# A change to a kernel

A Trainium2 kernel in raw Bass. Each change is traced through the code before it is run; then its result is given, and at the end why.

## The inputs

From the reference program:

~~~python
D_MODEL = 2048
BATCH = 1
SEQ = 256
DEPTH = 1
GRID_W = 64
CTX_LEN = 256
F32 = jnp.float32
HY_WIDTH = D_MODEL
HY_ORDER = 2
HY_SHORT = 3
HY_BANDS = 16
HY_EMB = 2 * HY_BANDS + 1
HY_FFN = 64
HY_MIN_DECAY = math.log(1e-2) / 1.5
HY_MAX_DECAY = math.log(1e-2) / 0.3
SSD_INNER = 2 * D_MODEL
SSD_HEAD_DIM = 64
SSD_HEADS = SSD_INNER // SSD_HEAD_DIM
SSD_STATE = 128
SSD_GROUPS = 8
SSD_HPG = SSD_HEADS // SSD_GROUPS
SSD_CONV = 3
SSD_CHUNK = 128
SSD_CONV_DIM = SSD_INNER + 2 * SSD_GROUPS * SSD_STATE
OFF_X = HY_ORDER * HY_WIDTH + HY_WIDTH
OFF_B = OFF_X + SSD_INNER
OFF_C = OFF_B + SSD_GROUPS * SSD_STATE
OFF_DT = OFF_C + SSD_GROUPS * SSD_STATE
OFF_Z = OFF_DT + 2 * SSD_HEADS
OFF_GATE = OFF_Z + SSD_INNER
N_COLS = OFF_GATE + 2 * D_MODEL
PEER_HEADS = 8
PEER_NKEYS = 128
PEER_EXPERTS = PEER_NKEYS * PEER_NKEYS
PEER_TOPK = 16
PEER_DKEY = 256
PEER_BLOCK = 128
DEEPNORM_ALPHA = (2.0 * DEPTH) ** 0.25
DEEPNORM_BETA = (8.0 * DEPTH) ** -0.25
~~~

The reference program's inputs, by name, type and shape:

~~~text
x: float32 [1, 256, 2048]
c: float32 [1, 2048]
ctx: float32 [1, 256, 2048]
c_ctx: float32 [2048]
ada_w: float32 [1, 2048, 12288]
ada_b: float32 [1, 12288]
w_in: float32 [1, 2048, 20608]
hy_conv_w: float32 [1, 3, 6144]
hy_conv_b: float32 [1, 6144]
hy_ffn_w1: float32 [1, 33, 64]
hy_ffn_b1: float32 [1, 64]
hy_freq1: float32 [1, 64]
hy_ffn_w2: float32 [1, 64, 64]
hy_ffn_b2: float32 [1, 64]
hy_freq2: float32 [1, 64]
hy_ffn_w3: float32 [1, 64, 4096]
hy_skip: float32 [1, 2, 2048]
ssd_conv_w: float32 [1, 3, 6144]
ssd_conv_b: float32 [1, 6144]
ssd_a_log: float32 [1, 2, 64]
ssd_dt_bias: float32 [1, 2, 64]
ssd_d: float32 [1, 2, 64]
ssd_norm_w: float32 [1, 4096]
w_branch_hy: float32 [1, 2048, 2048]
w_branch_ssd: float32 [1, 4096, 2048]
w_out: float32 [1, 2048, 2048]
ln1_g: float32 [1, 2048]
ln1_b: float32 [1, 2048]
peer_wq: float32 [1, 2048, 2048]
peer_subkeys: float32 [1, 8, 2, 128, 128]
peer_u: float32 [1, 16384, 2048]
peer_v: float32 [1, 16384, 2048]
ln2_g: float32 [1, 2048]
ln2_b: float32 [1, 2048]
~~~

## The kernel

This version passes the check below. Parts that the changes do not touch are left out, as marked.

~~~python
from contextlib import ExitStack
import numpy as np
import concourse.bass as bass
from concourse import mybir
ALU = mybir.AluOpType
ACT = mybir.ActivationFunctionType
# ... lines 7 to 12 stand in the diff
TT = T // P
KT = D // P
GROUPS = 8
HPG = 8
# ... lines 17 to 21 left out
HALF = P // 2
# ... lines 23 to 25 left out
PH, NKEY, TOPK = 8, 128, 16
ALPHA = 2.0 ** 0.25
RING = 4
# ... lines 29 to 38 left out
SQ_TILES = 16
# ... lines 40 to 43 left out
START_OUT = START_D + N_D
N_OUT = TT * SQ_TILES
START_Q = START_OUT + N_OUT
OUT_EARLY = 8
OUT_ORDER = [4 * n + 2 * half + kq for half in range(2) for n in range(NCHUNK) for kq in range(2)] + list(range(SQ_TILES))
# ... lines 49 to 51 left out
class Count:
    def __init__(self, sem):
        self.sem, self.base, self.k, self.per, self.it = sem, 0, 0, 0, None
    def enter(self, it, per, start=0):
        self.base += self.k - start * per
        self.k, self.it, self.per = 0, it, per
    def leave(self, trips):
        assert self.k == self.per, (self.sem, self.k)
        self.base += trips * self.per
        self.k, self.it = 0, None
    def now(self):
        return self.base + self.k if self.it is None else self.it * self.per + (self.base + self.k)
    def inc(self, ins):
        ins.then_inc(self.sem, 1)
        self.k += 1
        return self.now()
# ... lines 68 to 74 left out
def await_tile(pe, m, start, k, per=0, it=None):
    slot = (start + k) % RING
    full = 16 * ((start + k) // RING + 1)
# ... lines 78 to 89 left out
def block_a(nc, m, d):
    with ExitStack() as ctx:
        def sb(name, shape, dt=F32):
            return ctx.enter_context(nc.sbuf_tensor(name, shape, dt))
        m.spent = []
        def sem(name):
            handle = ctx.enter_context(nc.semaphore(name))
            m.spent.append(handle.num)
            return handle
        ps = m.ps
# ... lines 100 to 119 left out
        sel2 = sb("sel2", [P, 2])
# ... lines 121 to 166 left out
        with nc.Block() as block:
            @block.sync
            def _(sp):
# ... lines 170 to 184 left out
                for s in range(1, SLOTS):
# ... lines 186 to 188 left out
                    if s % 2 and s < SLOTS - 1:
                        part = s // 2
                        of = slice(5 * part, (5, 10, KT)[part])
# ... lines 192 to 212 left out
            def _(act):
# ... lines 214 to 242 left out
                def x_deviation(n):
                    act.wait_ge(x_varied, n + 1)
                    of = slice(TT * n, TT * n + TT)
# ... lines 246 to 265 left out
            def _(v):
# ... lines 267 to 279 left out
                def normalise_x(n):
                    rows = range(TT * n, TT * n + TT)
                    of = slice(TT * n, TT * n + TT)
# ... lines 283 to 358 left out
            def _(pe):
# ... lines 360 to 370 left out
                def filter_rows(s):
# ... lines 372 to 377 left out
                    for t in range(TT):
                        rows = slice(64 * t, 64 * t + 64)
# ... lines 380 to 390 left out
                def transpose(k):
                    for t in range(2 * TT):
                        mm = nc.tensor.transpose(ps[:, bank_of(k), t * P:(t + 1) * P], xin[:, t, k * P:(k + 1) * P], m.ident[:])
                    mm.then_inc(x_tr, 1)
# ... lines 395 to 458 left out
def block_b(nc, m, d):
    with ExitStack() as ctx:
        def sb(name, shape, dt=F32):
            return ctx.enter_context(nc.sbuf_tensor(name, shape, dt))
        m.spent_by_b = []
        def sem(name):
            handle = ctx.enter_context(nc.semaphore(name))
            m.spent_by_b.append(handle.num)
            return handle
        ps = m.ps
# ... lines 469 to 492 left out
        rows = sb("rows", [P, 2, HPG, 3 * P])
# ... lines 494 to 496 left out
        wend, after, ones_t = (chain[:, T * n:T * n + T] for n in range(12, 15))
# ... lines 498 to 554 left out
        with nc.Block() as block:
# ... lines 556 to 588 left out
            def _(pool):
                def add_gate_halves():
# ... lines 591 to 593 left out
                    half = KT // 2
# ... lines 595 to 623 left out
            def _(act):
# ... lines 625 to 656 left out
                def group(g, last):
# ... lines 658 to 696 left out
                    def squares():
# ... lines 698 to 740 left out
            def _(v):
                c = Count(st)
                def side_taps(g, ci, k, view, n):
                    src = ps[:, k % 4, 0:n * T].rearrange("p (s t) -> p s t", t=T)
# ... lines 745 to 790 left out
                for dst, lo in ((cum, 0), (after, T)):
                    for t in range(TT):
                        at, src = dst[:, t * P:(t + 1) * P], du[:, lo + t * P:lo + (t + 1) * P]
# ... lines 794 to 1037 left out
def gate_halves(m):
    spare = m.mT[:, :, T:2 * T]
    half = KT // 2
# ... lines 1041 to 1045 left out
def gate_products(nc, pe, m, c, k, which, done=True):
# ... lines 1047 to 1083 left out
def input_halves(m):
    y, spare = m.yhy, m.mT[:, :, T:2 * T]
    return [(y[:, lo:lo + 4, 0:P], y[:, KT // 2 + lo:KT // 2 + lo + 4, 0:P], y[:, lo:lo + 4, P:T], y[:, KT // 2 + lo:KT // 2 + lo + 4, P:T],
             spare[:, lo:lo + 4, 0:P], spare[:, KT // 2 + lo:KT // 2 + lo + 4, 0:P], spare[:, lo:lo + 4, P:T]) for lo in (0, 4)]
def block_c(nc, m, d):
    with ExitStack() as ctx:
        def sb(name, shape, dt=F32):
            return ctx.enter_context(nc.sbuf_tensor(name, shape, dt))
        def sem(name):
            return ctx.enter_context(nc.semaphore(name))
        ps = m.ps
# ... lines 1095 to 1135 left out
        with nc.Block() as block:
# ... lines 1137 to 1220 left out
            def _(v):
# ... lines 1222 to 1256 left out
                def chunk(c, final):
# ... lines 1258 to 1306 left out
                    for t in range(TT):
                        v.wait_ge(open_v, 4 * c + 3 + t)
                        half = wide[:, t, :].rearrange("p (g i n) -> p g i n", g=2, n=P)
                        if t == 0:
                            half = half[:, :, :, ::-1]
# ... lines 1312 to 1322 left out
            def _(pe):
                def chunk(c, last):
# ... lines 1325 to 1327 left out
                    def turn(first, t, bank):
                        for i in range(CT):
                            rows = u[:, i // 2, first + i % 2, P:T] if t else ur[:, i // 2, first + i % 2, :]
                            mm = nc.tensor.transpose(ps[:, bank, i * P:(i + 1) * P], rows, m.ident[:])
                        mm.then_inc(tr, 1)
                    def transform():
                        for b in range(2):
                            nc.tensor.matmul(ps[:, 4 + b, :], fwd[:, b, :], eo[:, b, :], start=True, stop=True)
                        for b in range(2):
                            half = slice(b * HALF, (b + 1) * HALF)
# ... lines 1338 to 1370 left out
                    for b in range(2):
                        for i in range(CT):
                            of = slice(i * P, (i + 1) * P)
# ... lines 1374 to 1388 left out
        mm = nc.tensor.matmul(m.ps[:, bank, :], m.mT[:, k, t * P:(t + 1) * P], m.ring[:, slot, kk * CH:(kk + 1) * CH],
                              start=(k == 0), stop=(k == KT - 1))
    mm.then_inc(m.w_used, 1)
def block_d(nc, m, d):
    with ExitStack() as ctx:
        def sb(name, shape, dt=F32):
            return ctx.enter_context(nc.sbuf_tensor(name, shape, dt))
        def sem(name):
            return ctx.enter_context(nc.semaphore(name))
        ps = m.ps
# ... lines 1399 to 1402 left out
        copied = sem("mod_copied")
# ... lines 1404 to 1410 left out
        gated = sem("outputs_gated")
# ... lines 1412 to 1414 left out
        TILES = (HALF_HY, HALF_SS)
# ... lines 1416 to 1424 left out
        def stationaries(ss, i):
            half = TILES[ss]
# ... lines 1427 to 1432 left out
        with nc.Block() as block:
# ... lines 1434 to 1479 left out
            def _(v):
# ... lines 1481 to 1493 left out
                def add_scan_halves(n):
                    def rows(g, t):
                        return yss[:, g, :].rearrange("p (k t) -> p k t", t=T)[:, :, t * P:(t + 1) * P]
                    of = slice(4 * n, 4 * n + 4)
# ... lines 1498 to 1537 left out
                done = 2
                for g in range(4):
# ... lines 1540 to 1549 left out
                    done = end + 1
# ... lines 1551 to 1620 left out
def block_ef(nc, m, d):
    with ExitStack() as ctx:
        def sb(name, shape, dt=F32):
            return ctx.enter_context(nc.sbuf_tensor(name, shape, dt))
        def sem(name):
            return ctx.enter_context(nc.semaphore(name))
        ps = m.ps
        UNITS = TT * PH
        NB = 4
        HB = 2 * PH
        PAIRS_OF = PH * TOPK
        ROWS = UNITS * TOPK
        HALF_D = D // 2
# ... lines 1634 to 1640 left out
        N_HOME = len(homes)
# ... lines 1642 to 1648 left out
        spare = m.mT[:, :, 0:T]
        q, qT = spare[:, 0:8, :], spare[:, 8:10, :]
        qst = sb("q_stats", [P, UNITS, 6])
        qmv = sb("q_mv", [P, UNITS, 2])
        qvar = sb("q_var", [P, UNITS])
        qr = sb("q_rstd", [P, UNITS])
        qtmp = sb("q_tmp", [P, UNITS])
        keys = sb("keys", [P, HB, NKEY])
        scores = sb("scores", [P, UNITS * 2, NKEY])
# ... lines 1658 to 1664 stand in the diff
        best = sb("best", [P, 2, TOPK])
        bidx = sb("best_index", [P, 2, TOPK], U32)
        top = sb("top", [P, TOPK])
        pos = sb("top_position", [P, TOPK], U32)
        bidxf = sb("best_index_f", [P, 2, TOPK])
        rank = sb("rank", [P, 2, TOPK], U32)
        rankf = sb("rank_f", [P, 2, TOPK])
        arg = sb("softmax_arg", [P, TOPK])
        ex = sb("softmax_exp", [P, TOPK])
        ssum = sb("softmax_sum", [P, 1])
        idle = sb("idle", [P, 16])
# ... lines 1676 to 1683 stand in the diff
            (m.u_rows[:].rearrange("p s n -> p (s n)"), m.mT[:].rearrange("p a b -> p (a b)")))]
        v_tile = m.yhy[:].rearrange("p a b -> p (a b)").rearrange("p (s n) -> p s n", n=HALF_D)
# ... lines 1686 to 1699 stand in the diff
        st = sem("e_dve_step")
        mix_r = sem("mix_read")
        mix_v = sem("mix_gated")
# ... lines 1703 to 1714 left out
        q_tr = sem("queries_transposed")
# ... lines 1716 to 1721 left out
        home_in = [sem(f"query_weights_home_{n}_loaded") for n in range(N_HOME)]
        home_used = sem("query_weight_homes_used")
        idx_v = sem("indices_ready")
# ... lines 1725 to 1730 left out
        diag_v = sem("pe_dots_taken")
        gel_a = sem("gelu_done")
# ... lines 1733 to 1739 stand in the diff
        acc_v = sem("v_rows_added")
        vt_in = [sem(f"v_tile_{n}_loaded") for n in range(NVT)]
# ... lines 1742 to 1747 left out
        out_st = sem("out_stored")
        PAIRS = [(0, 0), (1, 0), (0, 1), (1, 1), (2, 0), (2, 1), (3, 0), (3, 1)]
# ... lines 1750 to 1755 stand in the diff
            return j + 1 - min((j + 1) // 4, N_PE)
        N_DVE = dve_rows(ROWS - 1)
# ... lines 1758 to 1764 left out
        V_BY_PE = [k for k in range(ROWS - 4 * V_LAST, ROWS) if (k % 4 < 2 if k < ROWS - 2 * V_LAST else k % 2 == 0)]
        def v_pair(k):
            m = k - (ROWS - 2 * V_LAST)
            if m < 0:
                return PAIRS_OF * (k % TT) + k // TT
            return PAIRS_OF * (m // V_LAST) + PAIRS_OF - V_LAST + m % V_LAST
        def v_tile_of(k):
            return v_pair(k) // PAIRS_OF
        def v_by_pe(k):
            return sum(i <= k for i in V_BY_PE)
        def v_by_dve(k):
# ... lines 1776 to 1785 stand in the diff
        for c, u in ((2, 0), (3, 2)):
            at = [(u, 1), (u, 2), (u, 3), (u + 1, 0), (u + 1, 1), (u + 1, 2), (u + 1, 3), (u + 1, 3)]
# ... lines 1788 to 1797 left out
        with nc.Block() as block:
            @block.sync
            def _(sp):
                for dst, src in ((sc2, d.mod_rows[2 * KT:3 * KT]), (sh2, d.mod_rows[KT:2 * KT])):
                    sp.dma_start(dst.rearrange("p (o n) -> p o n", o=1),
                                 src.rearrange("(o a) n -> o (a n)", o=1).unsqueeze(0).to_broadcast([P, 1, D])).then_inc(mods_in, 16)
                sp.dma_start(iota[:], d.iota).then_inc(small, 16)
# ... lines 1805 to 1807 left out
                for n in range(RING + OUT_EARLY, N_OUT + SQ_TILES - N_HOME):
                    sp.wait_ge(m.w_used, START_OUT + n - RING + 1)
                    src = d.w_out[OUT_ORDER[n]] if n < N_OUT else d.w_q[n - N_OUT + (N_HOME if n >= N_OUT + 4 else 0)]
                    sp.dma_start(m.ring[:, n % RING, :], src).then_inc(m.w_full[n % RING], 16)
                    if n == 26:
                        store_h(0)
                    if n == N_OUT:
                        sp.dma_start(keys[:].rearrange("p a b -> p (a b)"), d.keys.rearrange("p a b c -> p (a b c)")).then_inc(keys_in, 16)
                    if n == N_OUT + 3:
                        for k, home in enumerate(homes):
                            if k == 2:
# ... lines 1819 to 1828 stand in the diff
                    sp.dma_start(v_tile[:, i % NVT, :], d.v_dense[i]).then_inc(vt_in[i % NVT], 16)
                for k in range(2 * TT):
                    sp.wait_ge(out_v, k + 1)
                    t, part = k // 2, slice(k % 2 * HALF_D, (k % 2 + 1) * HALF_D)
# ... lines 1833 to 1835 left out
            def _(pool):
# ... lines 1837 to 1844 left out
                for j in range(ROWS):
                    if j % TOPK == 0:
                        pool.wait_ge(idx_v, j // TOPK + 1)
# ... lines 1848 to 1851 left out
                        pool.wait_ge(h2_v, j - SLOTS + 1)
                    pool.sem_inc(pool_step, 1)
# ... lines 1854 to 1862 stand in the diff
                        pool.wait_ge(acc_v, v_by_dve(k - NV))
                    pool.sem_inc(pool_step, 1)
                    nc.gpsimd.indirect_dma_start(
                        v_slot[k % NV], None, d.v_rest, bass.IndirectOffsetOnAxis(ap=eidx[:, v_pair(k):v_pair(k) + 1], axis=0)).then_inc(v_in[k % NV], 16)
            @block.scalar
            def _(act):
                roots = iter(range(1, 20))
                def root(dst, src):
                    n = next(roots)
                    act.wait_ge(var_v, n)
                    nc.scalar.activation(dst, src, ACT.Sqrt).then_inc(sd_a, 1)
                def of_tile(t):
# ... lines 1875 to 1885 left out
                def copy_queries(c, t):
                    if t == 0:
                        act.wait_ge(q_mm, c + 1)
                    elif c == 1:
                        act.wait_ge(home_used, 4)
                    else:
                        act.wait_ge(m.w_used, START_Q + 4 * c + 4 - (N_HOME if c else 0))
                    if c >= 2:
                        act.wait_ge(q_tr, 4)
                    n = 2 * ((2 * c + t) % 4)
                    nc.scalar.copy(q[:, n:n + 2, :], ps[:, 4 + t, :].rearrange("p (a b) -> p a b", b=T)).then_inc(q_a, 1)
                def copy_columns(n):
                    act.wait_ge(q_tr, n + 1)
                    if n:
                        act.wait_ge(sc_pe, n)
                    nc.scalar.copy(qT, ps[:, TURN_BANK if n else 2, :].rearrange("p (a b) -> p a b", b=T)).then_inc(qT_a, 1)
                def copy_scores(n):
                    c, t = PAIRS[n]
                    act.wait_ge(sc_pe, n + 1)
                    nc.scalar.copy(scores[:, HB * t + 4 * c:HB * t + 4 * c + 4, :],
                                   ps[:, SCORE_BANK if n else 3, :].rearrange("p (a b) -> p a b", b=NKEY)).then_inc(sc_a, 1)
                def exps():
                    nc.scalar.activation(ex[:], arg[:], ACT.Exp).then_inc(ex_a, 1)
                def gelu(u):
                    act.wait_ge(dot_v, dve_rows(TOPK * u + TOPK - 1))
                    act.wait_ge(diag_v, min(NB * u + NB, N_PE))
# ... lines 1912 to 1914 left out
                def copy_quarter(k, g):
                    act.wait_ge(turn_p, 4 * k + g + 1)
                    if k:
                        act.wait_ge(dot_p, k)
                    nc.scalar.copy(turned_rows[:, g, :], ps[:, g % 2, :]).then_inc(turn_a, 1)
# ... lines 1920 to 1932 stand in the diff
                of_tile(0)
                of_tile(0)
                columns_of(0, range(4))
                of_tile(1)
                of_tile(1)
# ... lines 1938 to 1947 left out
                for u in range(UNITS):
                    for h in range(NB):
                        k = NB * u + h
                        if h == 1 and u:
                            gelu(u - 1)
# ... lines 1953 to 1958 stand in the diff
                        if u in GROUPS_AT:
                            c = PAIRS[GROUPS_AT[u][-1]][0]
# ... lines 1961 to 1965 left out
                        done, new = turns_at(u, h - 1) if h else turns_at(u - 1, NB - 1)
                        if done is not None:
# ... lines 1968 to 1983 stand in the diff
                act.wait_ge(vt_used, HALF)
                act.dma_start(h_last, d.h_rows).then_inc(last_in, 16)
# ... lines 1986 to 1988 left out
                for n, k in enumerate(V_BY_PE):
                    if n >= 4:
                        act.wait_ge(rows_pe, n - 3)
                    nc.scalar.activation(diagonal[:, n % 4, :], m.ident[:], ACT.Copy, scale=gate[:, v_pair(k):v_pair(k) + 1]).then_inc(diag_a, 1)
# ... lines 1993 to 1995 left out
            def _(v):
# ... lines 1997 to 2003 left out
                def of_tile(t):
# ... lines 2005 to 2014 left out
                def mix(t, n):
                    cols = slice(n * CH, (n + 1) * CH)
                    v.wait_ge(m.w_used, START_OUT + (16 + 4 * n + 4 if t else OUT_EARLY + 2 * n + 2))
# ... lines 2018 to 2035 left out
                def normalise_queries(group, meanwhile=None):
                    each = [(2 * n + a, q[:, 2 * ((2 * PAIRS[n][0] + PAIRS[n][1]) % 4) + a, :]) for n in group for a in range(2)]
                    of = slice(2 * group[0], 2 * group[-1] + 2)
# ... lines 2039 to 2045 left out
                    nc.vector.tensor_scalar(qvar[:, of], qmv[:, of, 1], 1e-6, None, ALU.add).then_inc(var_v, 1)
# ... lines 2047 to 2070 left out
                def rank_pairs(unit):
# ... lines 2072 to 2087 left out
                    cs.inc(nc.vector.tensor_scalar(rank[:, 0, :], pos[:], 4, None, ALU.logical_shift_right))
                    n = cs.inc(nc.vector.tensor_scalar(rank[:, 1, :], pos[:], TOPK - 1, None, ALU.bitwise_and))
                    v.wait_ge(sel, n)
                    n = cs.inc(nc.vector.tensor_copy(rankf[:], rank[:]))
# ... lines 2092 to 2098 stand in the diff
                    v.wait_ge(sel, n)
                    n = cs.inc(nc.vector.tensor_reduce(key_idx[:, :, of_unit], hot[:], AX, ALU.add))
                    v.wait_ge(sel, n)
                    nc.vector.scalar_tensor_tensor(eidx[:, of_unit], key_idx[:, 0, of_unit], float(NKEY), key_idx[:, 1, of_unit],
                                                   ALU.mult, ALU.add).then_inc(idx_v, 1)
# ... lines 2104 to 2111 left out
                def coefficients(u):
                    of_unit = slice(TOPK * u, TOPK * u + TOPK)
                    v.wait_ge(gel_a, u + 1)
                    nc.vector.tensor_tensor(gate[:, of_unit], gate[:, of_unit], gel[:], ALU.mult).then_inc(co_v, 1)
                def dot_row(j):
                    u, t = j // TOPK, j // (ROWS // TT)
                    v.wait_ge(u_in[j % NU], 16 * (j // NU) + 16)
                    nc.vector.tensor_tensor_reduce(out=u_slot[j % NU], in0=u_slot[j % NU], in1=h2[:, t, :], scale=1.0, scalar=0.0,
                                                   op0=ALU.mult, op1=ALU.add, accum_out=dots[:, u % 2, j % TOPK:j % TOPK + 1]).then_inc(dot_v, 1)
                def take_diagonal(k):
                    j = 4 * k + 3
                    n = j % TOPK
                    v.wait_ge(dot_p, k + 1)
                    if k:
# ... lines 2126 to 2143 stand in the diff
                    nc.vector.tensor_tensor(h2[:, 1, :], h2[:, 1, :], sc2, ALU.mult).then_inc(h2_p, 1)
                    v.wait_ge(h2_p, 4)
                    nc.vector.tensor_tensor(h2[:, 1, :], h2[:, 1, :], sh2, ALU.add).then_inc(h2_p, 1)
                def add_row(k):
                    t = v_tile_of(k)
                    coefficient = gate[:, v_pair(k):v_pair(k) + 1]
                    v.wait_ge(v_in[k % NV], 16 * (k // NV) + 16)
                    if k < TT:
                        nc.vector.tensor_scalar(acc[:, t, :], v_slot[k % NV], coefficient, None, ALU.mult).then_inc(acc_v, 1)
# ... lines 2153 to 2182 left out
                def last_norm(t):
# ... lines 2184 to 2186 left out
                    v.wait_ge(st, c.now())
# ... lines 2188 to 2210 left out
                for u in range(UNITS):
                    if u in (1, 3, 5, 6):
                        v.wait_ge(sc_a, {1: 2, 3: 5, 5: 7, 6: 8}[u])
                    for h in range(NB):
# ... lines 2215 to 2226 left out
                                weigh(u + 1)
                        if h == 1:
                            if u:
# ... lines 2230 to 2240 stand in the diff
                    if k in EARLY_AT:
                        finish_early_columns(*EARLY_AT[k])
# ... lines 2243 to 2252 left out
            def _(pe):
# ... lines 2254 to 2269 left out
                def project_q(c, kq, t):
# ... lines 2271 to 2281 left out
                    else:
                        slot = await_tile(pe, m, START_Q, n + 4 if n < 0 else n + 4 - N_HOME)
# ... lines 2284 to 2288 left out
                    if t == TT - 1:
                        mm.then_inc(home_used if 0 <= n < N_HOME else m.w_used, 1)
                    elif kq == 3:
                        mm.then_inc(q_mm, 1)
                def turn_queries(n):
# ... lines 2294 to 2299 left out
                    mm.then_inc(q_tr, 1)
# ... lines 2301 to 2324 left out
                def row_by_pe(k):
# ... lines 2326 to 2329 left out
                    if k >= 2:
                        pe.wait_ge(diag_v, k - 1)
# ... lines 2332 to 2337 left out
                    dot_quarter(k, 2)
                    dot_quarter(k, 3).then_inc(dot_p, 1)
# ... lines 2340 to 2364 stand in the diff
                    for t in range(TT):
                        for k in range(2):
                            mm = nc.tensor.matmul(ps[:, 2 * t + k, :], W[t][i // HALF][:, i % HALF, :], v_tile[:, i % NVT, k * CH:(k + 1) * CH],
                                                  start=(i == 0), stop=(i == NKEY - 1))
                            if i == NKEY - 1:
# ... lines 2370 to 2372 left out
                def row_onto(n, k):
                    t = v_tile_of(k)
                    of_tile = [i for i in V_BY_PE if v_tile_of(i) == t]
# ... lines 2376 to 2399 left out
                for u in range(UNITS):
                    for h in range(NB):
# ... lines 2402 to 2404 left out
                        done, new = turns_at(u, h)
                        if done is not None:
                            score(done)
                        if new is not None:
                            turn_queries(new)
                        for piece in PIECES.get((u, h), ()):
# ... lines 2411 to 2422 stand in the diff
                for n, k in enumerate(V_BY_PE):
                    row_onto(n, k)
SCRATCH = {
    "hf": (ORDER * NCHUNK, P, 3 * CH),
    "cum_rows": (P, 3 * P),
    "u_hy": (GROUPS, 6, P, T),
    "y_ssd": (GROUPS, P, XTILES * T),
# ... lines 2430 to 2435 stand in the diff
def build(nc, d):
    with ExitStack() as ctx:
        m = Args()
        def sb(name, shape, dt=F32):
            return ctx.enter_context(nc.sbuf_tensor(name, shape, dt))
        m.ps = ctx.enter_context(nc.psum_tensor("ps", [P, 8, 512], F32))
        m.ring = sb("ring", [P, RING, KT * P])
        m.w_full = [ctx.enter_context(nc.semaphore(f"ring_slot_{s}_full")) for s in range(RING)]
        m.w_used = ctx.enter_context(nc.semaphore("ring_tiles_used"))
        m.ident = sb("ident", [P, P])
        m.ones = sb("ones", [P, P])
        m.zeros = sb("zeros", [1, P], mybir.dt.bfloat16)
# ... lines 2448 to 2450 left out
        with ExitStack() as opening:
            def early(name, shape):
                return opening.enter_context(nc.sbuf_tensor(name, shape, F32))
# ... lines 2454 to 2467 left out
        m.u_rows = sb("u_rows", [P, SLOTS, D])
        m.e_in = ctx.enter_context(nc.semaphore("e_rows_loaded"))
        m.h_in = [ctx.enter_context(nc.semaphore(f"x_rows_{t}_loaded")) for t in range(TT)]
# ... lines 2471 to 2473 left out
def shape_constants():
# ... lines 2475 to 2489 left out
    t = np.arange(T, dtype=f) * f(1.0 / (T - 1))
    t[-1] = 1.0
    w = (f(2 * np.pi) * np.arange(T, dtype=f)) / f(T)
    arg = (linspace(1e-4, 15, 16)[None] * w[:, None]).astype(f).astype(np.float64)
    feats = np.concatenate([t[:, None], np.cos(arg), -np.sin(arg)], 1).T
    dist = np.abs(np.arange(T) - T // 2).astype(f) / f(T / 2)
# ... lines 2496 to 2502 stand in the diff
def blocks512(w):
    return w.reshape(4, 4, P, 4, 512).transpose(3, 0, 2, 1, 4).reshape(16, P, 4 * 512)
def layouts(i):
    a = {k: np.ascontiguousarray(v) for k, v in i.items()}
# ... lines 2507 to 2524 left out
    keys = p["peer_subkeys"].transpose(3, 0, 1, 2)
    def cols(v):
        return np.ascontiguousarray(v.reshape(-1, P).T)
    out = {
# ... lines 2529 to 2547 left out
        "hy_ffp": np.tile(np.stack([p["hy_ffn_b1"], p["hy_freq1"], p["hy_ffn_b2"], p["hy_freq2"]], 1), (2, 1)),
# ... lines 2549 to 2572 left out
~~~

## The check

Each version is built for the chip and then run in the instruction-level simulator with its race detector on. The run must end, and the outputs must be finite and agree with the reference within bounds. A version can fail by a data race, a semaphore race, a deadlock, NaN or inf, wrong values, a read of memory that it has not written, or a refusal by the build. The simulator fills memory that was never written with NaN and refuses most reads of bytes that still belong to an earlier tile. The race detector takes semaphore waits and drains, with what follows from them, as order. Queue order serves between TensorE's matmuls and transposes, except in the row-tile case below; on another engine it does not order a compute instruction's write after an earlier compute instruction's read, whatever the distance. It also counts as data races, when nothing orders them, two engines on one PSUM bank and 32-partition quadrant, reads included; two matmuls from different row tiles of one tiling mode into one bank and quadrant; and two Pool instructions in which different Q7 cores both read or both write the same 16 partitions, the cores being counted from each operand's start partition. A wait on an engine's compute instruction covers its earlier compute instructions. Most reads of SBUF or PSUM bytes last written under another tensor's name are refused, padding included.

## Change 1, to the kernel above

~~~diff
--- before.py
+++ after.py
@@ -7,6 +7,7 @@
 AX = mybir.AxisListType.X
 F32 = mybir.dt.float32
 U32 = mybir.dt.uint32
+BF16 = mybir.dt.bfloat16
 P = 128
 D = 2048
 T = 256
@@ -1658,7 +1659,7 @@
         gate = sb("expert_gate", [P, ROWS])
         eidx = sb("expert_indices", [P, ROWS], U32)
         key_idx = sb("key_indices", [P, 2, ROWS])
-        iota = sb("iota", [P, NKEY])
+        iota = sb("iota", [P, TOPK])
         cand, cand2, scan, scan2 = spare[:, 10, :], spare[:, 11, :], spare[:, 14, :], spare[:, 15, :]
         scan, scan2 = (a.rearrange("p (a b) -> p a b", b=NKEY) for a in (scan, scan2))
         hot = spare[:, 12:14, :].rearrange("p s (a b) -> p s a b", b=TOPK)
@@ -1676,8 +1677,9 @@
         dots = sb("dots", [P, 2, TOPK])
         gel = sb("gelu", [P, TOPK])
         junk = sb("masked_products", [P, P])
-        by_pair = sb("by_pair", [P, 3, P])
-        one_hot = keys
+        by_pair = sb("by_pair", [P, P])
+        pair_columns_0 = sb("pair_columns", [P, 8 * P])
+        one_hot = keys[:].rearrange("p (s r a) b -> p s r a b", s=2, r=2)
         ring_rows = m.ring[:].rearrange("p s n -> p (s n)")
         W = [[a.rearrange("p (i t) -> p i t", t=P) for a in pieces] for pieces in (
             (gate_rows.rearrange("p s n -> p (s n)"), ring_rows),
@@ -1686,14 +1688,20 @@
         NVT = 4
         scores_rows = scores[:].rearrange("p a b -> p (a b)")
         h_flat = m.h[:].rearrange("p a b -> p (a b)")
-        v_slot = [a[:, n * HALF_D:(n + 1) * HALF_D] for a in (scores_rows, h_flat) for n in range(4)]
+        v_slot = [a[:, n * HALF_D:(n + 1) * HALF_D] for a, n in [(scores_rows, 2), (scores_rows, 3)] + [(h_flat, i) for i in range(4)]
+                  + [(scores_rows, 0), (scores_rows, 1)]]
+        hot_rows = scores[:, 0:8, :].bitcast(BF16)
+        pair_columns = [a.bitcast(BF16).rearrange("p (r g n) -> p r g n", r=2, g=8) for a in (pair_columns_0[:], scores_rows[:, HALF_D:2 * HALF_D])]
+        pair_columns_raw = [a.rearrange("p (r g n) -> p r g n", r=2, g=8) for a in (pair_columns_0[:], scores_rows[:, HALF_D:2 * HALF_D])]
+        pair_rows = spare[:, 0:4, :].bitcast(BF16)
+        squares, digits = spare[:, 4, :].bitcast(U32), spare[:, 5:7, :].bitcast(U32)
         NV = len(v_slot)
         acc = turned_rows[:].rearrange("p a b -> p (a b)").rearrange("p (t n) -> p t n", n=HALF_D)
         gt2 = gate_rows[:, 0, :]
-        gated = keys[:].rearrange("p (r a) b -> p r (a b)", r=4)
+        gated = m.u_rows[:, TT:TT + 1, :].rearrange("p o (r n) -> p (o r) n", r=4)
         lng2, lnb2 = gate_rows[:, 1, :], gate_rows[:, 2, :]
         h_last = m.u_rows[:, 0:TT, :]
-        diagonal = sb("diagonal", [P, 4, P])
+        diagonal = keys[:, 0:4, :]
         mods_in = sem("e_scale_shift_rows_loaded")
         small = sem("f_small_loaded")
         keys_in = sem("keys_loaded")
@@ -1733,7 +1741,14 @@
         co_v = sem("coefficients_ready")
         pair_p = sem("by_pair_turned")
         pair_a = sem("by_pair_copied")
-        hot_v = sem("one_hots_ready")
+        hot_in = sem("key_polynomials_loaded")
+        prep_v = sem("pair_rows_step")
+        rows_st = sem("pair_rows_stored")
+        cols_in = [sem(f"pair_columns_{t}_loaded") for t in range(TT)]
+        hot_pe = sem("key_distances_computed")
+        hot_v = sem("first_one_hots_ready")
+        hot_a = sem("second_one_hots_ready")
+        w_v = sem("expert_weights_copied_by_dve")
         spread_p = sem("tokens_spread")
         w_a = sem("expert_weights_copied")
         v_in = [sem(f"v_row_{n}_gathered") for n in range(NV)]
@@ -1750,6 +1765,7 @@
         GROUPS_AT = {0: [1, 2, 3], 2: [4, 5], 4: [6, 7]}
         TURN_BANK, SCORE_BANK = 6, 7
         N_PE = UNITS * NB - 1
+        PREP = 8
         def on_pe(j):
             return j % 4 == 3 and j // 4 < N_PE
         def dve_rows(j):
@@ -1776,10 +1792,17 @@
             return k + 1 - v_by_pe(k)
         def v_by_dve_of(t, k):
             return max([i for i in range(k + 1) if v_tile_of(i) == t and i not in V_BY_PE], default=-1)
-        FIRST_SPREAD, LAST_SPREAD = (9, 0), (12, 3)
-        def spread_at(u, h):
-            k = 4 * (u - FIRST_SPREAD[0]) + h
-            return range(2 * k, 2 * k + 2) if FIRST_SPREAD <= (u, h) <= LAST_SPREAD else ()
+        FIRST_SPREAD = NB * (PH + 1)
+        GROUPS_4 = P // 4
+        def spread_at(step):
+            return range(step - FIRST_SPREAD, step - FIRST_SPREAD + 1) if FIRST_SPREAD <= step < NB * UNITS else range(0)
+        LEFT_OVER = range(NB * UNITS - FIRST_SPREAD, GROUPS_4)
+        def hot_banks(k):
+            return (4, 5) if k < GROUPS_4 or k % 2 == 0 else (0, 1)
+        def out_bank(k):
+            return 6 + k % 2 if k < GROUPS_4 else (6, 7, 2, 3)[k % 4]
+        def copied(k):
+            return 2 * (k + 1) if k < GROUPS_4 else GROUPS_4 + k + 1
         def later_pieces(c):
             return [(c, kq, t) for kq in range(4) for t in range(TT)]
         PIECES = {}
@@ -1819,10 +1842,21 @@
                                 store_h(1)
                                 sp.wait_ge(h2_p, 2 * TT + 1)
                             sp.dma_start(home, d.w_q[4 + k]).then_inc(home_in[k], 16)
+                def turn_pairs(t):
+                    sp.wait_ge(prep_v, PREP * (t + 1))
+                    for r in range(2):
+                        sp.dma_start(d.pair_rows[t, r].rearrange("t (a b) n -> t a (b n)", a=2), spare[:, 2 * r:2 * r + 2, :]).then_inc(rows_st, 16)
+                    sp.wait_ge(rows_st, 32 * (t + 1))
+                    for r in range(2):
+                        sp.dma_start(pair_columns_raw[t][:, r], d.pair_rows[t, r].rearrange("(g a) b n -> (a b) g n", g=8)).then_inc(cols_in[t], 16)
+                sp.wait_ge(idx_v, 4)
+                sp.dma_start(scores[:, 0:8, :], d.hot_rows.rearrange("p (a b) -> p a b", b=NKEY)).then_inc(hot_in, 16)
+                turn_pairs(0)
                 for i in range(NKEY):
                     if i == 0:
                         sp.wait_ge(dot_v, dve_rows(ROWS // 2 - 1))
                     if i == 2:
+                        turn_pairs(1)
                         sp.wait_ge(dot_v, N_DVE)
                     if i >= NVT:
                         sp.wait_ge(vt_used, i - NVT + 1)
@@ -1854,9 +1888,11 @@
                     nc.gpsimd.indirect_dma_start(
                         u_slot[j % NU], None, d.peer_u, bass.IndirectOffsetOnAxis(ap=eidx[:, j:j + 1], axis=0)).then_inc(u_in[j % NU], 16)
                 for k in range(ROWS):
-                    if k == 4:
+                    if k == 2:
                         pool.wait_ge(dot_v, N_DVE)
                         pool.wait_ge(turn_p, 4 * N_PE)
+                    if k == 6:
+                        pool.wait_ge(hot_pe, TT * GROUPS_4)
                     if k >= NV and k - NV in V_BY_PE:
                         pool.wait_ge(rows_pe, v_by_pe(k - NV))
                     elif k >= NV:
@@ -1920,13 +1956,18 @@
                 def copy_by_pair(t):
                     act.wait_ge(pair_p, t + 1)
                     if t:
-                        act.wait_ge(hot_v, P)
-                    nc.scalar.copy(by_pair[:].rearrange("p a b -> p (a b)"), ps[:, 4, 0:3 * P]).then_inc(pair_a, 1)
-                def copy_weights(t, n):
-                    k = n + t * P // 4
+                        act.wait_ge(hot_v, GROUPS_4)
+                    nc.scalar.copy(by_pair[:], ps[:, 2 if t else 4, 0:P]).then_inc(pair_a, 1)
+                def second_one_hots(k):
+                    act.wait_ge(hot_pe, k + 1)
+                    if k >= 2:
+                        act.wait_ge(spread_p, k - 1)
+                    nc.scalar.activation(one_hot[:, k % 2, 1], ps[:, hot_banks(k)[1], :].rearrange("p (a b) -> p a b", b=NKEY), ACT.Relu).then_inc(hot_a, 1)
+                def copy_weights(k):
                     act.wait_ge(spread_p, k + 1)
-                    tokens = ps[:, 4 + k % 4, :].rearrange("p (a i) -> p a i", i=NKEY)
-                    for half in range(2):
+                    t, n = divmod(k, GROUPS_4)
+                    tokens = ps[:, out_bank(k), :].rearrange("p (a i) -> p a i", i=NKEY)
+                    for half in range(1 if t else 2):
                         of = slice(half * HALF, (half + 1) * HALF)
                         nc.scalar.copy(W[t][half][:, :, 4 * n:4 * n + 4].rearrange("p i a -> p a i"), tokens[:, :, of]).then_inc(w_a, 1)
                 act.wait_ge(col_v, 1)
@@ -1953,6 +1994,14 @@
                         if h == 2 and u < UNITS - 1:
                             act.wait_ge(arg_v, u + 2)
                             exps()
+                        if (u, h) == (PH, 3):
+                            copy_by_pair(0)
+                            act.wait_ge(m.w_used, START_Q + SQ_TILES - N_HOME)
+                            act.wait_ge(home_used, N_HOME)
+                        for n in spread_at(k):
+                            second_one_hots(n)
+                            if n:
+                                copy_weights(n - 1)
                         if k < N_PE:
                             for g in range(4):
                                 copy_quarter(k, g)
@@ -1968,16 +2017,15 @@
                             copy_scores(done)
                         if new is not None:
                             copy_columns(new)
-                        if (u, h) == (PH, 3):
-                            copy_by_pair(0)
-                            act.wait_ge(m.w_used, START_Q + SQ_TILES - N_HOME)
-                            act.wait_ge(home_used, N_HOME)
-                        for n in spread_at(u, h):
-                            copy_weights(0, n)
+                second_one_hots(LEFT_OVER[0])
+                copy_weights(LEFT_OVER[0] - 1)
                 gelu(UNITS - 1)
-                copy_by_pair(1)
-                for n in range(P // 4):
-                    copy_weights(1, n)
+                for k in range(LEFT_OVER[0] + 1, TT * GROUPS_4):
+                    second_one_hots(k)
+                    if k == GROUPS_4:
+                        copy_by_pair(1)
+                    copy_weights(k - 1)
+                copy_weights(TT * GROUPS_4 - 1)
                 def spread(dst, src):
                     act.dma_start(dst.rearrange("p (o n) -> p o n", o=1),
                                   src.rearrange("(o a) n -> o (a n)", o=1).unsqueeze(0).to_broadcast([P, 1, D])).then_inc(last_in, 16)
@@ -2092,7 +2140,7 @@
                     v.wait_ge(sel, n)
                     for s in range(2):
                         n = cs.inc(nc.vector.tensor_tensor(hot[:, s], rankf[:, s, :].unsqueeze(2).to_broadcast([P, TOPK, TOPK]),
-                                                           iota[:, 0:TOPK].unsqueeze(1).to_broadcast([P, TOPK, TOPK]), ALU.is_equal))
+                                                           iota[:].unsqueeze(1).to_broadcast([P, TOPK, TOPK]), ALU.is_equal))
                     v.wait_ge(sel, n)
                     for s in range(2):
                         n = cs.inc(nc.vector.tensor_tensor(hot[:, s], hot[:, s], bidxf[:, s, :].unsqueeze(1).to_broadcast([P, TOPK, TOPK]), ALU.mult))
@@ -2126,18 +2174,38 @@
                         v.wait_ge(diag_v, k)
                     nc.vector.tensor_tensor_reduce(out=junk[:], in0=ps[:, 2 + k % 2, 0:P], in1=m.ident[:], scale=1.0, scalar=0.0,
                                                    op0=ALU.mult, op1=ALU.add, accum_out=dots[:, j // TOPK % 2, n:n + 1]).then_inc(diag_v, 1)
-                def one_hots(t, n):
+                def pair_polynomials(t):
+                    p = Count(prep_v)
+                    if t == 0:
+                        v.wait_ge(q_tr, len(PAIRS))
+                        p.inc(nc.vector.memset(pair_rows, 1.0))
+                    else:
+                        p.base = PREP
+                        v.wait_ge(rows_st, 32)
+                        p.inc(nc.vector.memset(idle[:, 8:9], 0.0))
+                    of_tile = slice(t * PAIRS_OF, (t + 1) * PAIRS_OF)
+                    index = key_idx[:, :, of_tile]
+                    p.inc(nc.vector.tensor_tensor(squares.rearrange("p (r n) -> p r n", r=2), index, index, ALU.mult))
+                    v.wait_ge(prep_v, p.now())
+                    p.inc(nc.vector.tensor_scalar(digits[:, 0, :], squares, 7, None, ALU.logical_shift_right))
+                    p.inc(nc.vector.tensor_scalar(digits[:, 1, :], squares, NKEY - 1, None, ALU.bitwise_and))
+                    v.wait_ge(prep_v, p.now())
+                    for r in range(2):
+                        p.inc(nc.vector.tensor_copy(pair_rows[:, 2 * r, 0:P], index[:, r, :]))
+                        p.inc(nc.vector.tensor_copy(pair_rows[:, 2 * r, P:3 * P].rearrange("p (a n) -> p a n", a=2), digits[:, :, r * P:(r + 1) * P]))
+                def first_one_hots(k):
+                    t, n = divmod(k, GROUPS_4)
                     v.wait_ge(pair_a, t + 1)
-                    done = n + t * P // 4
-                    if done >= 2:
-                        v.wait_ge(spread_p, done - 1)
-                    for a in range(4):
-                        token = 4 * n + a
-                        s = 2 * (token % 8)
-                        nc.vector.tensor_scalar(one_hot[:, s, :], iota[:], by_pair[:, 1, token:token + 1], by_pair[:, 0, token:token + 1],
-                                                ALU.is_equal, ALU.mult)
-                        nc.vector.tensor_scalar(one_hot[:, s + 1, :], iota[:], by_pair[:, 2, token:token + 1], None,
-                                                ALU.is_equal).then_inc(hot_v, 1)
+                    v.wait_ge(hot_pe, k + 1)
+                    if k >= 2:
+                        v.wait_ge(spread_p, k - 1)
+                    nc.vector.scalar_tensor_tensor(one_hot[:, k % 2, 0], ps[:, hot_banks(k)[0], :].rearrange("p (a b) -> p a b", b=NKEY), 0.0,
+                                                   by_pair[:, 4 * n:4 * n + 4].unsqueeze(2).to_broadcast([P, 4, NKEY]), ALU.max, ALU.mult).then_inc(hot_v, 1)
+                def copy_late_weights(k):
+                    n = k - GROUPS_4
+                    v.wait_ge(spread_p, k + 1)
+                    tokens = ps[:, out_bank(k), :].rearrange("p (a i) -> p a i", i=NKEY)
+                    nc.vector.tensor_copy(W[1][1][:, :, 4 * n:4 * n + 4].rearrange("p i a -> p a i"), tokens[:, :, HALF:NKEY]).then_inc(w_v, 1)
                 def modulate_rows():
                     v.wait_ge(h2_pe, 8)
                     v.wait_ge(h2_p, 3)
@@ -2230,11 +2298,17 @@
                                 coefficients(u - 1)
                             if u in GROUPS_AT:
                                 normalise_queries(GROUPS_AT[u])
-                        for n in spread_at(u, h):
-                            one_hots(0, n)
+                        for n in spread_at(k):
+                            first_one_hots(n)
+                        if (u, h) in ((PH - 1, 3), (UNITS - 2, 3)):
+                            pair_polynomials(u // PH)
+                first_one_hots(LEFT_OVER[0])
                 coefficients(UNITS - 1)
-                for n in range(P // 4):
-                    one_hots(1, n)
+                for k in range(LEFT_OVER[0] + 1, TT * GROUPS_4):
+                    first_one_hots(k)
+                    if k > GROUPS_4:
+                        copy_late_weights(k - 1)
+                copy_late_weights(TT * GROUPS_4 - 1)
                 for k in range(ROWS):
                     if k not in V_BY_PE:
                         add_row(k)
@@ -2340,25 +2414,38 @@
                 def turn_by_pair(t):
                     pe.wait_ge(co_v, PH * (t + 1))
                     if t:
-                        pe.wait_ge(w_a, 2 * P // 4)
+                        pe.wait_ge(diag_v, N_PE)
                     else:
                         pe.wait_ge(sc_a, len(PAIRS))
                         pe.wait_ge(q_a, 2 * NB)
-                    of_tile = slice(t * PAIRS_OF, (t + 1) * PAIRS_OF)
-                    for n, src in enumerate((gate[:, of_tile], key_idx[:, 0, of_tile], key_idx[:, 1, of_tile])):
-                        mm = nc.tensor.transpose(ps[:, 4, n * P:(n + 1) * P], src, m.ident[:])
+                    mm = nc.tensor.transpose(ps[:, 2 if t else 4, 0:P], gate[:, t * PAIRS_OF:(t + 1) * PAIRS_OF], m.ident[:])
                     mm.then_inc(pair_p, 1)
-                def spread_tokens(t, n):
-                    k = n + t * P // 4
+                def key_distances(k):
+                    t, n = divmod(k, GROUPS_4)
                     if n == 0:
-                        pe.wait_ge(pair_a, t + 1)
-                    if k >= 4:
-                        pe.wait_ge(w_a, 2 * (k - 3))
+                        pe.wait_ge(cols_in[t], 32)
+                        pe.wait_ge(hot_in, 16)
+                        pe.wait_ge(pair_a, 1)
+                    before = k - 1 if k <= GROUPS_4 else k - 2
+                    if before >= 0 and k != GROUPS_4 + 1:
+                        pe.wait_ge(hot_v, before + 1)
+                        pe.wait_ge(hot_a, before + 1)
+                    for r in range(2):
+                        mm = nc.tensor.matmul(ps[:, hot_banks(k)[r], :], pair_columns[t][:, r, n // 4, :], hot_rows[:, 2 * (n % 4):2 * (n % 4) + 2, :],
+                                              start=True, stop=True)
+                    mm.then_inc(hot_pe, 1)
+                def spread_tokens(k):
+                    pe.wait_ge(hot_v, k + 1)
+                    pe.wait_ge(hot_a, k + 1)
+                    if k >= GROUPS_4:
+                        pe.wait_ge(pair_a, TT)
+                    before = k - 2 if k < GROUPS_4 + 2 else k - 4
+                    if before >= 0 and out_bank(before) == out_bank(k):
+                        pe.wait_ge(w_a, copied(before))
+                        if before >= GROUPS_4:
+                            pe.wait_ge(w_v, before - GROUPS_4 + 1)
                     for a in range(4):
-                        token = 4 * n + a
-                        s = 2 * (token % 8)
-                        pe.wait_ge(hot_v, P * t + token + 1)
-                        mm = nc.tensor.matmul(ps[:, 4 + k % 4, a * NKEY:(a + 1) * NKEY], one_hot[:, s, :], one_hot[:, s + 1, :], start=True, stop=True)
+                        mm = nc.tensor.matmul(ps[:, out_bank(k), a * NKEY:(a + 1) * NKEY], one_hot[:, k % 2, 0, a, :], one_hot[:, k % 2, 1, a, :], start=True, stop=True)
                     mm.then_inc(spread_p, 1)
                 def sum_tile(i):
                     pe.wait_ge(vt_in[i % NVT], 16 * (i // NVT) + 16)
@@ -2411,12 +2498,19 @@
                             project_q(*piece)
                         if (u, h) == (PH, 2):
                             turn_by_pair(0)
-                        for n in spread_at(u, h):
-                            spread_tokens(0, n)
-                turn_by_pair(1)
-                for n in range(P // 4):
-                    spread_tokens(1, n)
-                pe.wait_ge(w_a, 2 * TT * P // 4)
+                        if k == FIRST_SPREAD - 1:
+                            key_distances(0)
+                        for n in spread_at(k):
+                            key_distances(n + 1)
+                            spread_tokens(n)
+                for k in range(LEFT_OVER[0], TT * GROUPS_4):
+                    if k + 1 < TT * GROUPS_4:
+                        key_distances(k + 1)
+                    spread_tokens(k)
+                    if k == LEFT_OVER[0]:
+                        turn_by_pair(1)
+                pe.wait_ge(w_a, copied(TT * GROUPS_4 - 1))
+                pe.wait_ge(w_v, GROUPS_4)
                 pe.wait_ge(diag_v, N_PE)
                 for i in range(NKEY):
                     sum_tile(i)
@@ -2430,6 +2524,7 @@
     "mod_rows": (4 * KT, P),
     "ada_raw": (GROUPS, 4, T),
     "h_rows": (P, TT, D),
+    "pair_rows": (TT, 2, P, 8, P // 2),
 }
 class Args:
     pass
@@ -2496,7 +2591,15 @@
     deltas = np.abs(linspace(np.log(1e-2) / 1.5, np.log(1e-2) / 0.3, D))
     window = np.exp((-dist[:, None] * deltas[None]).astype(np.float64)).reshape(TT, P, NCHUNK, CH).transpose(2, 1, 0, 3)
     return {"dft_filter": filt, "dft_fwd": fwd, "dft_inv": inv, "feats": feats, "window": window,
-            "iota": np.tile(np.arange(NKEY), (P, 1)), "sel2": np.arange(P)[:, None] % 32 == np.arange(2)[None]}
+            "iota": np.tile(np.arange(TOPK), (P, 1)), "hot_rows": key_polynomials(), "sel2": np.arange(P)[:, None] % 32 == np.arange(2)[None]}
+def key_polynomials():
+    i = np.arange(NKEY)
+    square = i * i
+    rows = np.stack([2 * i, np.full(NKEY, -NKEY), np.full(NKEY, -1), -NKEY * (square // NKEY), 1 - square % NKEY] + 3 * [0 * i])
+    table = np.zeros((16, 8, 4, 4, NKEY), np.float32)
+    for a in range(16):
+        table[a, :, a // 4, a % 4, :] = rows
+    return (table.reshape(P, -1).view(np.uint32) >> 16).astype(np.uint16).view(np.float32)
 def columns(w):
     n = w.shape[1] // P
     return w.reshape(KT, P, n, P).transpose(2, 1, 0, 3).reshape(n, P, KT * P)
~~~

### Trace

1. Hunks in order.
 - BF16 is added.
 - `iota` shrinks to [P,16]. `by_pair` shrinks to [P,P]. `pair_columns_0` is new, 4096 B. `one_hot` is a 5-D view of `keys`.
 - `v_slot` is reordered. `hot_rows` and `pair_columns[1]` lie in `scores`. `pair_rows`, `squares` and `digits` lie in `spare`.
 - `gated` moves to `u_rows` slot 2. `diagonal` becomes `keys[:, 0:4, :]`.
 - There are new semaphores, and schedule functions for banks 4/5, 0/1, 6/7 and 2/3.
 - SP gains the table load and `turn_pairs`. Pool waits at k=2 and k=6.
 - ACT gains `second_one_hots` and a changed `copy_weights`. DVE gains `pair_polynomials`, `first_one_hots` and `copy_late_weights`.
 - PE gains `key_distances` and a new `spread_tokens`. A DRAM scratch and a host table are added.

2. Space: iota -448, by_pair -1024, diagonal -2048, pair_columns +4096, net +576 B per partition. The total cannot be formed from the printed lines.

3. Is the polynomial exact? 1-(k-i)^2 = 2ik - 128·hi - lo - 128·(i²//128) + 1 - i²%128. The five table rows give exactly that. All factors (254, 127, 128·126, -126) fit bf16's 8 significant bits. The table index (a, row) gives partition 8a+row and block a//4, and `hot_rows[:, 2*(n%4):...]` picks 4 tokens of 128 keys, 512 columns. n=0 uses tokens 0..3 of group 0; n=31 uses group 7, block 3, tokens 124..127. Values agree.

4. Layout of the pair rows. `spare[:,0:4]` as bf16 is [P,4,512]. Row 2r holds key, hi, lo, 1, and row 2r+1 holds ones, so there are 8 blocks of 128. The store is [P,2,256] fp32 into (P,8,64). The read back `(g a) b n -> (a b) g n` has a stepping 512 and b 64, so it merges to 128 partitions, matching [P,8,64]. Fully written before it is read: the memset covers all four rows.

5. `pair_polynomials` count: memset, squares, two digits and four copies make 8 = PREP. For t=0, `q_tr` 8 releases the q rows. The wait at 4 orders the memset before the copies. For t=1, `rows_st` 32 implies `prep_v` 8 and both finished stores, so digits and rows may be overwritten; base 8 ends at 16. The exact ranking position for unit 15 is in left-out lines, but `weigh(u + 1)` within step 14 fits.

6. Table load over `scores[:,0:8]`: these are tile 0's units 0 to 3, and SP waits `idx_v` 4. `pair_columns[1]` is rows 8..15, units 4..7, written after `prep_v` 16. Pool slots 0 and 1 are rows 16..31, used after all 16 indices. Slots 2..5 lie in h and wait at k=2. Slots 6 and 7 overwrite the table and columns only after `hot_pe` 64. Each overwrite has its own wait.

7. Can the engines lock up at the start? PE at step 35 runs `key_distances(0)`, needing `pair_a` 1. ACT copies at (8,3) before its quarters, after PE's turn at (8,2), which needs `co_v` 8 from DVE at (8,1). At step 36 ACT and DVE make one-hots 0 from `hot_pe` 1, then PE does distances 1 and spread 0. ACT's `copy_weights(0)` comes at step 37. The leftover range is 28..31; spread 28 precedes `turn_by_pair(1)`, while ACT's gelu(15) waits on dots, and DVE's coefficients follow. No cycle shows.

8. Distance banks. For k=1..32 PE waits `hot_v` and `hot_a` to k. k=33 opens banks 0 and 1, whose last ACT reads precede PE's last dots. k=34 waits 33 for banks 4 and 5. DVE reads `hot_banks(k)[0]` and ACT reads `hot_banks(k)[1]`, so the two readers are on different banks. The STT has one PSUM input, the other being `by_pair` in SBUF. Slots of `one_hot` wait `spread_p` k-1, which is spread k-2 completed.

9. Output banks as seen by PE. k=32 writes bank 6 after `w_a` copied(30)=62. k=33 writes bank 7 after 64. k=34 writes bank 2, behind `pair_a` 2. k=35 writes bank 3, with `diag_v` 63 already passed. k=36 writes bank 6 after copied(32)=65 and `w_v` 1. Overwriting is guarded against both readers.

10. Do those two readers stay apart? In tile 1 ACT's `copy_weights(k)` runs half 0: `act.wait_ge(spread_p, k + 1)`, then it reads `ps[:, out_bank(k), :]`, columns with i in 0..63 of each token. DVE's `copy_late_weights(k)` runs `v.wait_ge(spread_p, k + 1)` and reads `tokens[:, :, HALF:NKEY]` of the same `out_bank(k)`. For k=32 both need `spread_p` 33 and both read bank 6 on all 128 partitions.

11. Could another wait separate them? Before its copy of 32, ACT runs `second_one_hots(33)`, waiting `hot_pe` 34 and `spread_p` 32, and earlier `copy_by_pair(1)` waits `hot_v` 32. DVE runs `first_one_hots(33)`, waiting `pair_a` 2, `hot_pe` 34 and `spread_p` 32. Neither waits for the other's copy: ACT never waits on `w_v`, and DVE never on `w_a`. PE waits for both only before reusing the bank, at k=36. For k=48 (bank 6) the pattern is identical. For k=63, bank 3, PE's final waits come after both. Disjoint columns do not help: the Trainium skill's PSUM page says a collision goes by bank and 32-partition quadrant, ScalarE read against VectorE read included. So 32 pairs of accesses are unordered.

12. Remaining places. `W[1][1]` overwrites `spare` only after spread 32, which follows `cols_in[1]`, so the row stores are done and the ranking buffers free. `W[1][0]` over `u_rows` follows gelu(15)'s full dot counts. `diagonal` in `keys` follows ACT's wait for `spread_p` 64. `gated` is used in left-out lines; its four 512-wide rows match the final sums, but that use cannot be checked. `h_last` still waits `vt_used` 64.

13. Weighing: values, counts and bank reuse by PE hold. The unordered ACT and DVE reads of one output bank in tile 1 exist on every schedule, starting at k=32, and the check counts them as a data race. A hidden space or build refusal is the lesser alternative. The forecast is a race on PSUM bank 6.

Verdict before the run: it fails with a data race (chance of passing: 4 in 100).

### Result

The version failed with a data race.

~~~text
PsumBankConflict: PSUM bank conflict (core 0): Activation READ(ps) and the earlier DVE READ(ps) both use PSUM bank 6, partitions 0-31, and nothing orders them: the earlier instruction is DVE instruction #3095 and engine Activation is only synchronized with DVE instructions through #3093.
Prior Instruction I-13476 : DVE TensorCopy wait:S[tokens_spread]>=33 out=[dt.float32@mT_set:[[8192, 128], [1, 4], [128, 64]]] in=[dt.float32@ps_set+3136:[[4096, 128], [128, 4], [1, 64]]]  update:S[expert_weights_copied_by_dve]++1
Current Instruction I-11277 : ACT TensorCopy wait:S[tokens_spread]>=33 out=[dt.float32@u_rows_set:[[8192, 128], [1, 4], [128, 64]]] in=[dt.float32@ps_set+3072:[[4096, 128], [128, 4], [1, 64]]]  update:S[expert_weights_copied]++1
~~~

## Trying a fix

Steps 10 and 11 found it: I-11277 is ACT's half-0 read (`ps_set+3072`) and I-13476 is DVE's `HALF:NKEY` read (`ps_set+3136`) of bank 6 at k=32, both behind only `tokens_spread` 33. DVE must wait for `w_a` at `copied(k)`.

~~~diff
--- before.py
+++ after.py
@@ -2205,4 +2205,5 @@
                     n = k - GROUPS_4
                     v.wait_ge(spread_p, k + 1)
+                    v.wait_ge(w_a, copied(k))
                     tokens = ps[:, out_bank(k), :].rearrange("p (a i) -> p a i", i=NKEY)
                     nc.vector.tensor_copy(W[1][1][:, :, 4 * n:4 * n + 4].rearrange("p i a -> p a i"), tokens[:, :, HALF:NKEY]).then_inc(w_v, 1)
~~~

`copied(32)` is 65, the count after ACT's single copy of k=32, and `copied(63)` is 96, so each late read follows ACT's read of its bank. ACT reaches copy k after one-hots k+1, which need only `hot_pe` k+2 and `spread_p` k; DVE has already given its one-hots k+1, so no cycle arises. PE still guards reuse by both counts. The remaining risk is a second fault in the closing stages, where aliases rest on left-out lines. Chance of passing: 77 in 100.

The patched version passed the check.

The run bears out that the unordered reads of a shared output bank were the fault the check met: with DVE waiting for `w_a`, the whole check passes (the patched version was not run on a chip). This cures it and keeps the split. It gives up the overlap of the two half copies of one k. The forecast's two phrases about one-hots k+1, ACT's and DVE's, do not hold at k=63, since neither engine makes one-hots 64; no cycle follows. No printed place needs the same mending.

## Why change 1 failed

The deciding rule, in the Trainium skill's PSUM page and in the check, goes by bank and 32-partition quadrant, reads against reads included. Before the change ACT alone copied the weights, so each output bank had one reader. That page measured such overlaps on trn2 as `PSUM_COLLISION` with mostly wrong data in the readers, so on a chip these copies would be expected to raise that error and mostly read wrong data when they overlap (this kernel: not run).

The trace in hindsight. The forecast was right, and steps 10 and 11 decided it. Recounted: `copied(30)` is 62, the leftover range is 28..31, k=32..63 gives 32 pairs, and the space change is +576 B. The patched version keeps the new buffers and the polynomial code unchanged and passed the check, which settles step 2's open space total, step 5's hidden ranking order and step 12's unseen use of `gated`, as far as this check goes. Those three rested on left-out lines.

To carry over. When a change splits the draining of one PSUM tile between ScalarE and VectorE, list both readers' banks for each step: disjoint columns do not separate them, so give each engine its own banks, or its own 32-partition quadrants of a bank, or order the two reads.
